# A change to a kernel

A Trainium2 kernel in raw Bass. Each change is traced through the code before it is run; then its result is given, and at the end why.

## The inputs

From the reference program:

~~~python
D_MODEL = 1024
BATCH = 1
SEQ = 1024
DEPTH = 1
HEAD_DIM = 64
MIX_WIDTH = D_MODEL
A_WIDTH = D_MODEL // 4
A_HEADS = A_WIDTH // HEAD_DIM
A_DK = HEAD_DIM
A_DV = HEAD_DIM
B_WIDTH = D_MODEL // 2
B_BLOCKS = B_WIDTH // HEAD_DIM
B_CONV = 4
LRU_C = 8.0
C_WIDTH = MIX_WIDTH - A_WIDTH - B_WIDTH
C_HEADS = C_WIDTH // HEAD_DIM
C_DV = HEAD_DIM
C_DK = C_DV // 2
C_GATE_RANK = 16
C_GATE_NORM = 16.0
CHUNK = 64
D_FF = 2688
FFN_CONV = 3
EPS = 1e-6
F_FLOOR = 1e-20
IN_SIZES = (A_HEADS * A_DK, A_HEADS * A_DK, A_HEADS * A_DV, A_HEADS * A_DV,
            B_WIDTH, B_WIDTH,
            C_HEADS * C_DK, C_HEADS * C_DK, C_WIDTH, C_WIDTH, C_GATE_RANK)
IN_SPLITS = tuple(int(s) for s in np.cumsum(IN_SIZES)[:-1])
IN_COLS = int(sum(IN_SIZES))
DEPTH_2 = 2
D_MIX = D_MODEL
DIFF_HEADS = D_MIX // 256
DIFF_QK_DIM = HEAD_DIM
DIFF_V_DIM = 2 * HEAD_DIM
DSA_HEADS = D_MIX // 256
DSA_DIM = HEAD_DIM
IDX_HEADS = D_MIX // 128
IDX_DIM = HEAD_DIM
FOX_HEADS = D_MIX // 256
def setup_inputs(seed=0):
    out = dict(first_inputs(seed))
    for name, value in second_inputs(seed + 1).items():
        if name != "x":
            out[name + "_2"] = value
    return out
def setup_inputs(seed=0):
    import zlib
    import numpy as np
    out = dict(_drawn_inputs(seed))
    spreads = {}
    factors = {'hgrn_norm': 3.836,
     'rg_b_a': 6.26,
     'rg_b_x': 4.231,
     'gla_b_gate': 4.09,
     'gla_norm': 3.833,
     'b_f_2': 64.0,
     'lam_q1_2': 4.803,
     'lam_k1_2': 7.592,
     'lam_q2_2': 3.426,
     'lam_k2_2': 3.443,
     'g_subln_2': 22.646}
    for name, (base, spread) in spreads.items():
        noise = np.random.default_rng([zlib.crc32(name.encode()), seed]).standard_normal(out[name].shape)
        drawn = base * np.exp(spread * noise) if base else spread * noise
        out[name] = jnp.asarray(drawn.astype(out[name].dtype))
    for name, factor in factors.items():
        out[name] = (out[name] * factor).astype(out[name].dtype)
    return out
~~~

## The kernel

This version passes the check below. Parts that the changes do not touch are left out, as marked.

~~~python
import math
from contextlib import ExitStack
import numpy as np
import concourse.bass as bass
from concourse import mybir
FP32 = mybir.dt.float32
FP32R = mybir.dt.float32r
BF16 = mybir.dt.bfloat16
INT32 = mybir.dt.int32
ACT = mybir.ActivationFunctionType
ALU = mybir.AluOpType
AX = mybir.AxisListType
P = 128
S = 1024
D = 1024
NT = S // P
KT = D // P
HALF = 512
# ... lines 19 to 43 left out
FIRST_AT = CONST_AT["level"][0]
# ... lines 45 to 80 left out
class Kit:
    def __init__(self, nc, ctx):
        self.nc, self.ctx = nc, ctx
        self.psum = ctx.enter_context(nc.psum_tensor("psum", [P, 8, HALF], FP32))
# ... lines 85 to 97 left out
    def pair(self, n):
        return self.psum[:, 2 * n:2 * n + 2, :].rearrange("p b n -> p (b n)")
# ... lines 100 to 106 left out
    def wait(self, n=None):
# ... lines 108 to 115 left out
def norm_stage(kit, tag, X, XT, ident, gain, bias=None, eps=EPS, keep=False, rest=None,
# ... lines 117 to 121 left out
    gain_in, squares, stats, root, rows, turned, copied, parted, dve_own = (
        kit.sem(f"{tag}_{n}") for n in ("gain_in", "squares", "stats", "root", "rows", "turned", "copied",
                                        "parted", "dve_own"))
    with ExitStack() as mem:
# ... lines 126 to 135 left out
        with nc.Block() as block:
# ... lines 137 to 154 left out
            def _(act):
# ... lines 156 to 158 left out
                            act.wait_ge(x_in[t], 16)
                        act.activation(junk[:, :], X[:, t, :], ACT.Square,
                                       accum_out=sums[:, t:t + 1]).then_inc(squares, 1)
                        act.wait_ge(squares, t + 1)
                act.wait_ge(stats, NT + 1 if layer else 1)
                src = mv[:, :, 1] if layer else sums[:, :]
                act.activation(dev[:, :], src, ACT.Sqrt, scale=1.0 if layer else 1.0 / D,
                               bias=eps_col[:, :]).then_inc(root, 1)
                for t in range(NT):
                    act.wait_ge(turned, t + 1)
                    act.activation(XT[:, :, t * P:(t + 1) * P],
                                   kit.pair(t % 2).rearrange("p (k n) -> p k n", k=KT),
                                   ACT.Copy).then_inc(copied, 1)
            @block.vector
            def _(dve):
                own = Own(dve, dve_own)
                if layer:
                    for t in range(NT):
                        for n in range(2):
                            own(dve.bn_stats(bn[:, t, n, :], X[:, t, n * HALF:(n + 1) * HALF]))
                        own.wait()
                        dve.bn_aggr(mv[:, t, :], bn[:, t, :, :]).then_inc(stats, 1)
                dve.memset(eps_col[:, :], eps).then_inc(stats, 1)
                dve.wait_ge(root, 1)
                own.then(dve.reciprocal(inv[:, :], dev[:, :]))
                dve.wait_ge(gain_in, 32 if layer else 16)
                def norm(t):
                    out = X[:, t, :] if keep else H[:, t % 2, :]
                    if not keep and t >= 2:
                        dve.wait_ge(turned, t - 1)
                    if layer:
                        own.then(dve.tensor_scalar(out, X[:, t, :], mv[:, t, 0:1], inv[:, t:t + 1],
                                                   ALU.subtract, ALU.mult))
                        own.then(dve.tensor_tensor(out, out, G[:, :], ALU.mult))
                        dve.tensor_tensor(out, out, B[:, :], ALU.add).then_inc(rows, 1)
                    else:
                        dve.scalar_tensor_tensor(out, X[:, t, :], inv[:, t:t + 1], G[:, :],
                                                 ALU.mult, ALU.mult).then_inc(rows, 1)
                for t in range(NT + 1):
                    if t < NT:
                        norm(t)
                    if rest is not None and t:
                        at = slice((t - 1) * P, t * P)
                        dve.wait_ge(copied, t)
                        dve.tensor_tensor(rest[:, :, at], kit.pair((t - 1) % 2).rearrange("p (k n) -> p k n", k=KT),
                                          XT[:, :, at].bitcast(FP32), ALU.subtract).then_inc(parted, 1)
            @block.tensor
            def _(pe):
                for t in range(NT):
                    src = X[:, t, :] if keep else H[:, t % 2, :]
                    pe.wait_ge(rows, t + 1)
                    if t >= 2:
                        pe.wait_ge(copied if rest is None else parted, t - 1)
                    for k in range(KT):
# ... lines 213 to 218 stand in the diff
    return pe.matmul(out, a2, b1, start=False, stop=stop)
class Wide:
    def __init__(self, width, take):
        self.width, self.take = width, take
class Unit:
    def __init__(self, width, by, take, store=None):
        self.width, self.by, self.take, self.store = width, by, take, store
def product_stage(kit, tag, XT, rest, items, units, slots=8, rope=None, place=None, rot_place=None, beside=None,
                  wides=()):
    nc = kit.nc
    n_pairs = 3 if rope else 4
    w_in = [kit.sem(f"{tag}_w_in{s}") for s in range(slots)]
    products, taken_act, taken_dve, act_own, dve_own, scaled, swapped = (
        kit.sem(f"{tag}_{n}") for n in ("products", "taken_act", "taken_dve", "act_own", "dve_own",
                                        "scaled", "swapped"))
    split, rounded, bank_done, wide_taken = (kit.sem(f"{tag}_{n}") for n in ("split", "rounded", "bank_done",
                                                                             "wide_taken"))
    PARTS = 2
    stores = [u for u, unit in enumerate(units) if unit.store]
    stored = [kit.sem(f"{tag}_stored{s}") for s in range(2)] if stores else []
    by_act = [u for u, unit in enumerate(units) if unit.by == "act"]
    by_dve = [u for u, unit in enumerate(units) if unit.by != "act"]
    ropes = [u for u, unit in enumerate(units) if unit.by == "rope"]
    with ExitStack() as mem:
        W = sbuf(nc, mem, f"{tag}_W", [P, slots, 1024]) if place is None else place
        W1 = sbuf(nc, mem, f"{tag}_W1", [P, PARTS, 1024], FP32R)
        W2 = sbuf(nc, mem, f"{tag}_W2", [P, PARTS, 1024], FP32R)
        if rope:
            cos, sin, swap = rope
            rot = sbuf(nc, mem, f"{tag}_rot", [P, 2, S]) if rot_place is None else rot_place
            straight = sbuf(nc, mem, f"{tag}_straight", [P, 2, S])
        with nc.Block() as block:
            def wait_taken(eng, u):
                if units[u].by == "act":
                    eng.wait_ge(taken_act, by_act.index(u) + 1)
                elif units[u].by == "rope":
                    eng.wait_ge(scaled, ropes.index(u) + 1)
                else:
                    eng.wait_ge(taken_dve, [v for v in by_dve if units[v].by == "dve"].index(u) + 1)
            @block.sync
            def _(sp):
                for i, (src, width) in enumerate(items):
                    if i >= slots:
                        sp.wait_ge(split, i - slots + 1)
                    dst = W[:, i % slots, 0:width]
                    if len(src.shape) == 3:
                        dst = dst.rearrange("p (a n) -> p a n", a=src.shape[1])
# ... lines 266 to 271 stand in the diff
                        pe.wait_ge(taken_dve, n)
                    for c in range(2):
                        last = pe.matmul(kit.pair(3)[:, c * HALF:(c + 1) * HALF], swap,
                                         rot[:, n % 2, c * HALF:(c + 1) * HALF], start=True, stop=True)
                    last.then_inc(swapped, 1)
                for u, unit in enumerate(units):
                    pe.wait_ge(split, u + 1)
                    if u >= n_pairs:
                        wait_taken(pe, u - n_pairs)
                    out = kit.pair(u % n_pairs)
                    m = unit.width
                    w1, w2 = (a[:, u % PARTS, 0:KT * m].rearrange("p (k m) -> p k m", k=KT)
                              for a in (W1, W2))
                    for c in range(2):
                        at = slice(c * HALF, (c + 1) * HALF)
                        for k in range(KT):
                            last = three_products(pe, out[0:m, at], w1[:, k, :], w2[:, k, :], XT[:, k, at],
                                                  rest[:, k, at], k == 0, k == KT - 1)
                    last.then_inc(products, 1)
                    if u - 1 in ropes:
                        swap_halves(ropes.index(u - 1))
                if len(units) - 1 in ropes:
                    swap_halves(len(ropes) - 1)
                if wides:
                    for u in range(max(0, len(units) - n_pairs), len(units)):
                        wait_taken(pe, u)
                    if ropes:
                        pe.wait_ge(taken_dve, len(by_dve))
                for n, wide in enumerate(wides):
                    for k in range(KT):
                        i = len(units) + n * KT + k
                        pe.wait_ge(split, i + 1)
                        for t in range(NT):
                            if k == 0 and n:
                                pe.wait_ge(wide_taken, NT * (n - 1) + t + 1)
                            at = slice(t * P, (t + 1) * P)
                            last = three_products(pe, kit.psum[:, t, 0:wide.width], XT[:, k, at], rest[:, k, at],
                                                  W1[:, i % PARTS, 0:wide.width], W2[:, i % PARTS, 0:wide.width],
                                                  k == 0, k == KT - 1)
                            if k == KT - 1 and t < NT - 1:
                                last.then_inc(bank_done, 1)
                        last.then_inc(products, 1)
            @block.scalar
            def _(act):
                own = Own(act, act_own)
                for n, u in enumerate(by_act):
                    if beside:
                        beside.count_on_act(act, BISECTIONS * (n + 1) // len(by_act))
                    act.wait_ge(products, u + 1)
                    if u in stores and stores.index(u) >= 2:
                        n = stores.index(u)
                        act.wait_ge(stored[n % 2], 16 * (n // 2))
                    units[u].take(act, kit.pair(u % n_pairs), own).then_inc(taken_act, 1)
                    if u in stores:
                        act.wait_ge(taken_act, by_act.index(u) + 1)
# ... lines 327 to 348 left out
            def _(dve):
# ... lines 350 to 353 left out
                def add_partner(n, dst, split):
                    dve.wait_ge(swapped, n + 1)
                    if split is None:
                        dve.tensor_tensor(dst, dst, kit.pair(3), ALU.add).then_inc(taken_dve, 1)
                        return
                    for i, tile in enumerate(split):
                        half = slice(64 * i, 64 * i + 64)
                        last = dve.tensor_tensor(tile[half, :], dst[half, :], kit.pair(3)[half, :], ALU.add)
                    last.then_inc(taken_dve, 1)
                for u in by_dve:
                    dve.wait_ge(products, u + 1)
                    out = kit.pair(u % n_pairs)
# ... lines 366 to 393 left out
def rglru_stage(kit, BX, BG, XT, spare, d):
    nc = kit.nc
    NB = 4
    params, blocks, zeroed, ready, conv, gates, sig, decay, root, gelu, own_d, own_a, done = (
        kit.sem(f"lru_{n}") for n in ("params", "blocks", "zeroed", "ready", "conv", "gates", "sig", "decay",
                                      "root", "gelu", "own_d", "own_a", "done"))
    with ExitStack() as mem:
# ... lines 401 to 407 left out
        with nc.Block() as block:
# ... lines 409 to 424 left out
            def _(dve):
# ... lines 426 to 465 left out
                for j in range(NB):
                    dve.wait_ge(root, j + 1)
# ... lines 468 to 473 left out
            def _(pe):
                pe.wait_ge(blocks, 16 * 4)
                for j in range(NB):
                    pe.wait_ge(conv, j + 1)
                    for n in range(2):
                        if j >= 2:
                            pe.wait_ge(sig, 2 * (j - 2) + n + 1)
                        for c in range(2):
                            last = pe.matmul(kit.pair(2 * n + j % 2)[:, c * HALF:(c + 1) * HALF],
                                             W[:, n, j, :], XC[:, j, c * HALF:(c + 1) * HALF],
# ... lines 484 to 486 left out
            def _(act):
# ... lines 488 to 491 left out
                for j in range(NB):
                    for n, dst in enumerate((R, GI)):
                        act.wait_ge(gates, 2 * j + n + 1)
                        act.activation(dst[:, j, :], kit.pair(2 * n + j % 2), ACT.Sigmoid,
# ... lines 496 to 507 left out
                for j in range(NB):
                    act.wait_ge(ready, 4 + j)
                    act.activation(TH[:, j, :], TH[:, j, :], ACT.Sqrt).then_inc(root, 1)
def gate_prep_stage(kit, AF, AK, CLR, LF, spare, d):
# ... lines 512 to 514 left out
    with ExitStack() as mem:
# ... lines 516 to 519 left out
        with nc.Block() as block:
# ... lines 521 to 529 left out
            def _(pe):
                pe.wait_ge(params, 48)
                for c in range(2):
                    last = pe.matmul(kit.pair(0)[:, c * HALF:(c + 1) * HALF], UP[:, :],
                                     CLR[:, c * HALF:(c + 1) * HALF], start=True, stop=True)
                last.then_inc(low, 1)
            @block.scalar
            def _(act):
# ... lines 538 to 541 left out
                act.activation(E, kit.pair(0), ACT.Abs, bias=par[:, 2:3]).then_inc(own_a, 1)
# ... lines 543 to 551 left out
            def _(dve):
# ... lines 553 to 567 left out
                own.then(dve.tensor_scalar(Y, kit.pair(0), par[:, 2:3], 0.0, ALU.add, ALU.min))
# ... lines 569 to 574 left out
def gla_stage(kit, Q, K, LF, VA, VC, O, XT, X, spare, ident, level, heads, keep):
# ... lines 576 to 585 left out
    with ExitStack() as mem:
# ... lines 587 to 599 left out
        with nc.Block() as block:
# ... lines 601 to 607 left out
            def _(dve):
# ... lines 609 to 613 left out
                for p, (first, dk) in enumerate(PASS_ROWS):
# ... lines 615 to 661 left out
                    for c in range(NT):
# ... lines 663 to 666 left out
                        bank = kit.pair(step % 2)
# ... lines 668 to 696 left out
            def _(act):
                own = Own(act, own_a)
                for p in range(NP):
                    g = tile_of[p]
                    if p == 0 or tile_of[p - 1] != g:
# ... lines 702 to 713 left out
                        for c in range(2):
                            act.wait_ge(kt_done, 2 * g + c + 1)
                            act.activation(KLT[:, c * HALF:(c + 1) * HALF], kit.psum[:, 4 + c, :], ACT.Copy
# ... lines 717 to 722 left out
            def _(pe):
                def scores(p, c):
# ... lines 725 to 727 left out
                    bank = kit.pair(step % 2)
# ... lines 729 to 768 left out
def head_norm_stage(kit, tag, O, parts, heads, width, gains, eps, copies, ident, scale=None, silu=True, also=()):
    nc = kit.nc
    also_in = kit.sem(f"{tag}_also_in")
    gain_in, sq, root, gated, sums, rows, turned, copied, own_d = (
        kit.sem(f"{tag}_{n}") for n in ("gain_in", "sq", "root", "gated", "sums", "rows", "turned", "copied",
                                        "own_d"))
    W = heads * width
    with ExitStack() as mem:
# ... lines 777 to 780 left out
        with nc.Block() as block:
# ... lines 782 to 792 left out
            def _(act):
# ... lines 794 to 798 left out
                act.activation(ss, ss, ACT.Sqrt, scale=1.0 / width, bias=eps_col).then_inc(root, 1)
# ... lines 800 to 802 left out
                for t in range(NT):
                    act.wait_ge(turned, t + 1)
                    for n, (_, dst) in enumerate(copies):
                        ins = act.activation(dst[:, t * P:(t + 1) * P],
                                             kit.pair(t % 2)[:, n * P:(n + 1) * P], ACT.Copy)
                    ins.then_inc(copied, 1)
            @block.vector
            def _(dve):
                own = Own(dve, own_d)
                own(dve.memset(eps_col, eps))
                own.wait()
                dve.wait_ge(gain_in, 16 * len(gains))
                if scale is not None:
                    own.then(dve.tensor_scalar(G, G, scale, None, ALU.mult))
                for t in range(NT):
                    dve.wait_ge(sq, t + 1)
                    dve.tensor_reduce(ss[:, t, :], SQ[:, t % 2, :].rearrange("p (h w) -> p h w", h=heads),
                                      AX.X, ALU.add).then_inc(sums, 1)
                dve.wait_ge(root, 1)
                own.then(dve.reciprocal(ss, ss))
                if silu:
                    dve.wait_ge(gated, len(parts))
                for t in range(NT):
                    o = O[:, t, 0:W].rearrange("p (h w) -> p h w", h=heads)
                    own.then(dve.tensor_tensor(o, o, ss[:, t, :].unsqueeze(2).to_broadcast([P, heads, width]),
                                               ALU.mult))
                    own.then(dve.tensor_tensor(O[:, t, 0:W], O[:, t, 0:W], G, ALU.mult))
                    for n, (at, w, gate) in enumerate(parts):
                        ins = dve.tensor_tensor(O[:, t, at:at + w], O[:, t, at:at + w], gate[:, t, :], ALU.mult)
                    ins.then_inc(rows, 1)
            @block.tensor
            def _(pe):
                for t in range(NT):
                    pe.wait_ge(rows, t + 1)
                    if t >= 2:
                        pe.wait_ge(copied, t - 1)
                    for n, (c, _) in enumerate(copies):
                        last = pe.transpose(kit.pair(t % 2)[:, n * P:(n + 1) * P],
                                            O[:, t, c * P:(c + 1) * P], ident)
                    last.then_inc(turned, 1)
def residual_stage(kit, tag, tiles, w_view, X, alpha, chunk):
    nc = kit.nc
    K = len(tiles)
    n_chunks = D // chunk
    w_in = [kit.sem(f"{tag}_w_in{s}") for s in range(2)]
    products, added = kit.sem(f"{tag}_products"), kit.sem(f"{tag}_added")
    with ExitStack() as mem:
        W = sbuf(nc, mem, f"{tag}_W", [P, 2, K, chunk])
        with nc.Block() as block:
            @block.sync
            def _(sp):
                for c in range(n_chunks):
                    if c >= 2:
                        sp.wait_ge(products, NT * (c - 1))
                    sp.dma_start(W[:, c % 2, :, :], w_view[:, :, c * chunk:(c + 1) * chunk]
# ... lines 858 to 863 stand in the diff
                        n = c * NT + t
                        if n >= 8:
                            pe.wait_ge(added, n - 7)
                        for k in range(K):
                            last = pe.matmul(kit.psum[:, n % 8, 0:chunk], tiles[k][:, t * P:(t + 1) * P],
                                             W[:, c % 2, k, :], start=k == 0, stop=k == K - 1)
                        last.then_inc(products, 1)
            @block.vector
            def _(dve):
                for n in range(n_chunks * NT):
                    c, t = divmod(n, NT)
                    dve.wait_ge(products, n + 1)
                    x = X[:, t, c * chunk:(c + 1) * chunk]
                    dve.scalar_tensor_tensor(x, x, alpha, kit.psum[:, n % 8, 0:chunk], ALU.mult, ALU.add
                                             ).then_inc(added, 1)
def ffn_stage(kit, XT, REST, X, d):
    nc = kit.nc
    GROUP = 7
    GROUPS = FT // GROUP
    RAW, SLOTS = 4, 2
    ITEMS = 4 * GROUP
    w_in = [kit.sem(f"ffn_w_in{s}") for s in range(RAW)]
    begun = kit.sem("ffn_begun")
    params, padded, split, rounded, used, banks, gate_out, conv, gelu, val_out, parts, added, own_d = (
        kit.sem(f"ffn_{n}") for n in ("params", "padded", "split", "rounded", "used", "banks", "gate_out", "conv",
                                      "gelu", "val_out", "parts", "added", "own_d"))
    SPLIT_CREDIT, USED_CREDIT, CONV_CREDIT, PARTS_CREDIT, ADDED_CREDIT = RAW, SLOTS, 2, 2, 1
    BANKS = 2 * (NT - 1)
    def width(i):
        return KT * P if i < 2 * GROUP else HALF
    with ExitStack() as mem:
        W = sbuf(nc, mem, "ffn_W", [P, RAW, KT * P])
        W1 = sbuf(nc, mem, "ffn_W1", [P, SLOTS, KT * P], FP32R)
        W2 = sbuf(nc, mem, "ffn_W2", [P, SLOTS, KT * P], FP32R)
        PR1 = sbuf(nc, mem, "ffn_PR1", [P, GROUP, S], FP32R)
        PR2 = sbuf(nc, mem, "ffn_PR2", [P, GROUP, S], FP32R)
        par = sbuf(nc, mem, "ffn_par", [P, 4, GROUP])
        G = sbuf(nc, mem, "ffn_G", [P, 2, 2 + S])
        Y = sbuf(nc, mem, "ffn_Y", [P, 2, S])
        with nc.Block() as block:
            @block.sync
            def _(sp):
                with sp.Fori(0, GROUPS) as g:
                    sp.wait_ge(conv, GROUP * g + CONV_CREDIT)
                    sp.dma_start(par.rearrange("p n f -> p (n f)"), d["ffn_par"][g]).then_inc(params, 16)
                    for i in range(ITEMS):
                        sp.wait_ge(split, ITEMS * g + (i + 1))
                        if i < 2 * GROUP:
                            src = d["ffn_w_val" if i % 2 else "ffn_w_gate"][GROUP * g + i // 2]
                        else:
                            c, j = divmod(i - 2 * GROUP, GROUP)
                            src = d["ffn_w_down"][GROUP * g + j][:, c * HALF:(c + 1) * HALF]
                        sp.dma_start(W[:, i % RAW, 0:width(i)], src).then_inc(w_in[i % RAW], 16)
            @block.gpsimd
# ... lines 918 to 929 left out
            def _(pe):
                def wait_weights(g, i):
                    pe.wait_ge(split, ITEMS * g + (i + 1 + SPLIT_CREDIT))
                def product(g, i, pair):
                    wait_weights(g, i)
                    w1, w2 = (a[:, i % SLOTS, :].rearrange("p (k m) -> p k m", k=KT) for a in (W1, W2))
                    for c in range(2):
                        for k in range(KT):
                            at = slice(c * HALF, (c + 1) * HALF)
                            last = three_products(pe, kit.pair(pair)[:, at], w1[:, k, :], w2[:, k, :], XT[:, k, at],
# ... lines 940 to 942 left out
                with pe.Fori(0, GROUPS) as g:
# ... lines 944 to 953 left out
                    for c in range(2):
                        for j in range(GROUP):
# ... lines 956 to 959 left out
                            for n, t in enumerate((0, 1, 2, 3, 6, 7, 4, 5)):
# ... lines 961 to 965 left out
                                last = three_products(pe, kit.psum[:, t, :], PR1[:, j, at], PR2[:, j, at],
                                                      W1[:, i % SLOTS, 0:HALF], W2[:, i % SLOTS, 0:HALF],
# ... lines 968 to 972 left out
            def _(act):
# ... lines 974 to 977 left out
                with act.Fori(0, GROUPS) as g:
                    for j in range(GROUP):
                        act.wait_ge(used, ITEMS * g + (2 * j + 1 + USED_CREDIT))
                        act.wait_ge(conv, GROUP * g + (j - 1 + CONV_CREDIT + (j == 0)))
                        act.activation(G[:, j % 2, 2:2 + S], kit.pair(j % 2), ACT.Copy).then_inc(gate_out, 1)
# ... lines 983 to 986 left out
            def _(dve):
# ... lines 988 to 996 left out
                def finish(g, j, own):
# ... lines 998 to 1000 left out
                    dve.tensor_tensor(y, y, kit.pair(2 + j % 2), ALU.mult).then_inc(val_out, 1)
# ... lines 1002 to 1009 left out
                with dve.Fori(0, GROUPS) as g:
# ... lines 1011 to 1018 left out
                    for c in range(2):
                        for n, t in enumerate((0, 1, 2, 3, 6, 7, 4, 5)):
# ... lines 1021 to 1024 left out
                            x = X[:, t, c * HALF:(c + 1) * HALF]
                            dve.tensor_tensor(x, x, kit.psum[:, t, :], ALU.add).then_inc(added, 1)
def first_block(kit, ctx, residual, C, d):
# ... lines 1028 to 1036 left out
    with mix:
# ... lines 1038 to 1050 left out
        items += [(d["w_in_tok"][k * P:(k + 1) * P, c * HALF:(c + 1) * HALF], HALF)
# ... lines 1052 to 1058 left out
        wides = [Wide(HALF, lambda act, bank, t, dst=dst: act.activation(dst[:, t, :], bank, ACT.Copy))
# ... lines 1060 to 1102 left out
def index_stage(kit, IQ, IW, IS, AM, causal):
# ... lines 1104 to 1107 left out
    with ExitStack() as mem:
        R = sbuf(nc, mem, "ix_R", [P, SLOTS, S])
        with nc.Block() as block:
            @block.tensor
            def _(pe):
                for t in range(NT):
                    n = P * (t + 1)
                    for h in range(H):
# ... lines 1116 to 1118 left out
                        for c in range(0, n, HALF):
                            e = min(n, c + HALF)
                            last = pe.matmul(kit.pair(j % SLOTS)[:, c:e], IQ[:, h // 2, t * P:(t + 1) * P],
# ... lines 1122 to 1124 left out
            def _(act):
                for j in range(NT * H):
# ... lines 1127 to 1130 left out
                    act.activation(R[:, j % SLOTS, 0:n], kit.pair(j % SLOTS)[:, 0:n], ACT.Relu).then_inc(bent, 1)
# ... lines 1132 to 1234 left out
def attend_stage(kit, tag, heads, q, k, v, dv, O, out_at, ident, identb, mask, masked_all, decay=None,
# ... lines 1236 to 1246 left out
    scored, greatest, exped, ready, turned, taken_a, taken_v, summed, out, own_d = (
        kit.sem(f"{tag}_{n}") for n in ("scored", "greatest", "exped", "ready", "turned", "taken_a", "taken_v",
                                        "summed", "out", "own_d"))
    def groups_of(j):
        return [g for g, (jj, _, _) in enumerate(groups) if jj == j]
    with ExitStack() as mem:
# ... lines 1253 to 1257 left out
        with nc.Block() as block:
            @block.tensor
            def _(pe):
                def scores(j):
                    t, h = jobs[j]
                    n = P * (t + 1)
                    for m in range(maps):
# ... lines 1265 to 1267 left out
                        for c in range(0, n, HALF):
                            e = min(n, c + HALF)
                            dst = kit.pair(i % 2)
# ... lines 1271 to 1293 left out
                def weigh(j):
# ... lines 1295 to 1304 left out
                    last.then_inc(summed, 1)
# ... lines 1306 to 1312 left out
            def take_group(eng, g, sem, copy):
                j, b0, b1 = groups[g]
                eng.wait_ge(turned, g + 1)
                if j >= 2:
                    eng.wait_ge(summed, j - 1)
# ... lines 1318 to 1320 left out
            def _(act):
                for j in range(J + LAG):
                    if j < J:
# ... lines 1324 to 1326 left out
                        for m in range(maps):
                            i = j * maps + m
                            act.wait_ge(greatest, i + 1)
                            act.activation(PR[:, j % RING, m, 0:n], kit.pair(i % 2)[:, 0:n], ACT.Exp,
# ... lines 1331 to 1337 left out
            def _(dve):
                own = Own(dve, own_d)
                def maxima(j):
                    n = P * (jobs[j][0] + 1)
                    for m in range(maps):
                        i = j * maps + m
                        dve.wait_ge(scored, i + 1)
                        dve.tensor_reduce(nmax[:, j, m:m + 1], kit.pair(i % 2)[:, 0:n], AX.X, ALU.max,
# ... lines 1346 to 1357 left out
                def result(j):
                    t, h = jobs[j]
                    at = out_at + h * dv
                    dve.wait_ge(summed, j + 1)
# ... lines 1362 to 1432 left out
def finish_stage(kit, tag, OD, OS, GATE, w_out, XD, XT, REST, g_subln, keep_scale, ln_g, ln_b, ident):
# ... lines 1434 to 1441 left out
    (gains, sq, summed, root, inverse, scaled, turned, mixed, products, stats, ln_root, rows, ln_turned,
     copied, own_d) = (kit.sem(f"{tag}_{n}") for n in (
         "gains", "sq", "summed", "root", "inverse", "scaled", "turned", "mixed", "products", "stats",
         "ln_root", "rows", "ln_turned", "copied", "own_d"))
    with ExitStack() as mem:
# ... lines 1447 to 1460 left out
        with nc.Block() as block:
            @block.sync
            def _(sp):
# ... lines 1464 to 1471 left out
                for c in range(2):
                    sp.dma_start(W[:, :, c * HALF:(c + 1) * HALF], w_out[:, :, c * HALF:(c + 1) * HALF]
# ... lines 1474 to 1495 left out
            def _(act):
                for t in range(NT):
                    if t >= 2:
                        act.wait_ge(summed, t - 1)
                    act.activation(SQ[:, t % 2, :], OD[:, t, :], ACT.Square).then_inc(sq, 1)
                act.wait_ge(summed, NT + 1)
                act.activation(ss, ss, ACT.Sqrt, scale=1.0 / P, bias=eps[:, 0:1]).then_inc(root, 1)
# ... lines 1503 to 1508 left out
                for t in range(NT):
# ... lines 1510 to 1512 left out
                    act.activation(XT[:, :, t * P:(t + 1) * P],
                                   kit.pair(1).rearrange("p (k n) -> p k n", k=KT), ACT.Copy).then_inc(copied, 1)
            @block.vector
            def _(dve):
# ... lines 1517 to 1519 left out
                for t in range(NT):
                    dve.wait_ge(sq, t + 1)
                    dve.tensor_reduce(ss[:, t, :], SQ[:, t % 2, :].rearrange("p (h w) -> p h w", h=H),
                                      AX.X, ALU.add).then_inc(summed, 1)
                dve.sem_inc(summed, 1)
                dve.wait_ge(gains, 48)
                own.then(dve.tensor_scalar(gain, gain, keep_scale, None, ALU.mult))
                dve.wait_ge(root, 1)
                dve.reciprocal(ss, ss).then_inc(inverse, 1)
                def gate(t):
                    dve.wait_ge(gate_in[t % 2], 16 * (t // 2 + 1))
                    dve.wait_ge(turned, t + 1)
                    psum = kit.pair(0).rearrange("p (k n) -> p k n", k=KT)
                    if t >= 2:
                        dve.wait_ge(products, t - 1)
                    dve.scalar_tensor_tensor(XM[:, t % 2, 0:H, :], psum[:, 0:H, :], gain, GT[:, t % 2, 0:H, :],
                                             ALU.mult, ALU.mult)
                    dve.tensor_tensor(XM[:, t % 2, H:, :], psum[:, H:, :], GT[:, t % 2, H:, :], ALU.mult
                                      ).then_inc(mixed, 1)
                gate(0)
                def part(t):
                    at = slice(t * P, (t + 1) * P)
                    dve.wait_ge(copied, t + 1)
                    dve.tensor_tensor(REST[:, :, at], kit.pair(1).rearrange("p (k n) -> p k n", k=KT),
                                      XT[:, :, at].bitcast(FP32), ALU.subtract).then_inc(parted, 1)
                for t in range(NT):
                    if t + 1 < NT:
                        gate(t + 1)
                    if t >= 2:
                        part(t - 2)
                    x = X[:, t % XS, :]
                    dve.wait_ge(x_in[t % XS], 16 * (t // XS + 1))
                    dve.wait_ge(products, t + 1)
                    own.then(dve.scalar_tensor_tensor(x, x, ALPHA, kit.pair(2 + t % 2), ALU.mult, ALU.add))
                    for n in range(2):
                        own(dve.bn_stats(bn[:, n, :], x[:, n * HALF:(n + 1) * HALF]))
                    own.wait()
                    dve.bn_aggr(mv[:, t, :], bn).then_inc(stats, 1)
                    dve.wait_ge(ln_root, t + 1)
                    own.then(dve.reciprocal(inv[:, t:t + 1], dev[:, t:t + 1]))
                    own.then(dve.tensor_scalar(x, x, mv[:, t, 0:1], inv[:, t:t + 1], ALU.subtract, ALU.mult))
                    own.then(dve.tensor_tensor(x, x, G, ALU.mult))
                    dve.tensor_tensor(x, x, B, ALU.add).then_inc(rows, 1)
                part(NT - 2)
                part(NT - 1)
            @block.tensor
            def _(pe):
                def turn(t):
                    pe.wait_ge(scaled, t + 1)
                    if t:
                        pe.wait_ge(mixed, t)
                    for k in range(KT):
                        O = OD if k < H else OS
                        last = pe.transpose(kit.pair(0)[:, k * P:(k + 1) * P],
                                            O[:, t, k % H * P:(k % H + 1) * P], ident)
                    last.then_inc(turned, 1)
                def turn_norm(t):
                    pe.wait_ge(rows, t + 1)
                    if t:
                        pe.wait_ge(parted, t)
# ... lines 1580 to 1586 stand in the diff
                    else:
                        pe.wait_ge(mixed, NT)
                    if t >= 2:
                        pe.wait_ge(rows, t - 1)
                    for c in range(2):
                        if t == 0:
                            pe.wait_ge(w_in[c], 16)
                        for k in range(KT):
                            last = pe.matmul(kit.pair(2 + t % 2)[:, c * HALF:(c + 1) * HALF],
                                             XM[:, t % 2, k, :], W[:, k, c * HALF:(c + 1) * HALF],
                                             start=k == 0, stop=k == KT - 1)
                    last.then_inc(products, 1)
                    if t:
                        turn_norm(t - 1)
                turn_norm(NT - 1)
def rows_of(w, c, e):
    return [(w[k * P:(k + 1) * P, c:e], e - c) for k in range(KT)]
def layer(kit, l, XD, XT, REST, C, cos, sin, LAM, OM, GATE, d):
    nc = kit.nc
    ident, causal, swap = C("ident"), C("causal"), C("swap")
    pick = C("pick").rearrange("p (h n) -> p h n", h=4)
    w_feat, w_tok = d["w2_feat"][l], d["w2_tok"][l]
    attn, ends = ExitStack(), ExitStack()
    flat = OM.rearrange("p h n -> p (h n)")
    OD, OS = (OM[:, n, :].rearrange("p (t n) -> p t n", t=NT) for n in range(2))
    with attn:
        identb = sbuf(nc, attn, "identb", [P, P], BF16)
        causalb = sbuf(nc, attn, "causalb", [P, P], BF16)
        early = ExitStack()
        SQ = sbuf(nc, early, "SQ", [P, 4, S])
        VS = sbuf(nc, early, "VS", [P, NT, 328])
        FB = sbuf(nc, early, "FB", [P, S], BF16)
        pickb = sbuf(nc, early, "pickb", [P, 4, P], BF16)
        AM = sbuf(nc, early, "AM", [P, NT])
        MB = sbuf(nc, early, "MB", [P, KEYS], BF16)
        index = ExitStack()
        IW = sbuf(nc, index, "IW", [P, NT, 8])
        FF = sbuf(nc, index, "FF", [4, S])
        IQ = sbuf(nc, index, "IQ", [P, 6, S])
        items = [(w_feat[m], S) for m in range(8)] + [(d["w2_ff"][l], KT * 4)]
        items += rows_of(w_tok, 0, 328)
        dst = [SQ[:, 0, :], SQ[:, 1, :], None] + [IQ[:, j, :] for j in range(4)] + [None]
        split = {2: (SQ[:, 2, :], SQ[:, 3, :]), 7: (IQ[:, 4, :], IQ[:, 5, :])}
        units = []
        def take_keys(pair):
            def take(act, psum, own):
                act.activation(FQ[0:64, 2 + 2 * pair, :], psum[0:64, :], ACT.Copy)
                return act.activation(FQ[64:P, 3 + 2 * pair, :], psum[64:P, :], ACT.Copy)
            return take
        for m in range(8):
            units.append(Unit(P, "rope", (dst[m], QK_SCALE if m < 2 else 1.0, split.get(m))))
        units.append(Unit(4, "act", copy_into(FF, rows=4)))
        wides = [Wide(328, lambda act, bank, t: act.activation(VS[:, t, :], bank, ACT.Copy))]
        clear_stage(kit, "za", [t[64 * (1 - i % 2):64 * (2 - i % 2), :] for i, t in enumerate(
# ... lines 1641 to 1652 left out
        with ExitStack() as mem:
# ... lines 1654 to 1657 left out
            items = [(w_feat[8 + m], S) for m in range(12)] + rows_of(w_tok, 328, 840)
            units = [Unit(P, "act", copy_into(FQ[:, m, :], scale=QK_SCALE)) for m in range(2)]
            units += [Unit(P, "act", take_keys(m)) for m in range(2)]
            units += [Unit(P, "act",
                           lambda act, psum, own, m=m: act.activation(staged[m % 2], psum, ACT.Silu),
                           store=(GATE[:, m, :], staged[m % 2])) for m in range(KT)]
            wides = [Wide(HALF, lambda act, bank, t: act.activation(DV[:, t, :], bank, ACT.Copy))]
            product_stage(kit, "tk", XT, REST, items, units, slots=1, beside=topk, wides=wides)
        attend_stage(kit, "sp", 4, lambda h, m, t: SQ[:, h // 2, t * P:(t + 1) * P],
                     lambda h, m, c, e: SQ[:, 2 + h % 2, c:e], lambda h, b: VS[:, b, 0:P], 64, OS, 0,
                     ident, identb, lambda t, c, e: MB[:, keys_at(t) + c:keys_at(t) + e], True)
        attend_stage(kit, "fg", 4, lambda h, m, t: FQ[:, h // 2, t * P:(t + 1) * P],
                     lambda h, m, c, e: FQ[:, 2 + h, c:e],
                     lambda h, b: VS[:, b, 72 + P * (h // 2):200 + P * (h // 2)], 64, OS, 256, ident, identb,
                     lambda t, c, e: causalb, False,
                     v_at=lambda h: 64 * (h % 2),
                     decay=lambda h, c, e: (pickb[:, h, :], FB[:, c:e]))
        early.close()
        DQ = sbuf(nc, late, "DQ", [P, 12, S])
        items = [(w_feat[20 + m], S) for m in range(8)]
        units = [Unit(P, "rope", (DQ[:, m, :], QK_SCALE, None)) for m in range(4)]
        units += [Unit(P, "rope", (None, 1.0, (DQ[:, 2 * m - 4, :], DQ[:, 2 * m - 3, :])))
                  for m in range(4, 8)]
        clear_stage(kit, "zd", [DQ[64 * (1 - m % 2):64 * (2 - m % 2), 4 + m, :] for m in range(8)])
        lent = flat[:, 0:4 * S].rearrange("p (s n) -> p s n", n=S)
        product_stage(kit, "pd", XT, REST, items, units, slots=2, rope=(cos, sin, swap),
                      place=lent[:, 0:2, :], rot_place=lent[:, 2:4, :])
        attend_stage(kit, "df", 4, lambda h, m, t: DQ[:, h, t * P:(t + 1) * P],
                     lambda h, m, c, e: DQ[:, 4 + 2 * h + m, c:e],
                     lambda h, b: DV[:, b, 128 * h:128 * h + 128], 128, OD, 0, ident, identb,
                     lambda t, c, e: causalb, False, minus_lam=LAM[:, 0:1])
        late.close()
    ends.close()
    finish_stage(kit, "fin", OD, OS, GATE, d["w_out_2"][l].rearrange("(k p) n -> p k n", p=P), XD, XT, REST,
                 d["g_subln_2"][l], LAM[:, 1:2], d["ln_g_2"][l], d["ln_b_2"][l], ident)
def second_block(kit, X, residual, XD, XT, REST, C, d):
    nc = kit.nc
    with ExitStack() as mem:
        ROPE = sbuf(nc, mem, "ROPE", [P, 2 * S])
        LAM = sbuf(nc, mem, "LAM", [P, 2])
        OM = sbuf(nc, mem, "OM2", [P, 2, NT * HALF])
        GATE = nc.dram_tensor("GATE", (P, KT, S), FP32).ap()
        norm_stage(kit, "finalnorm", X, XT, C("ident"), d["norm_final"], keep=True, rest=REST, store=XD,
                   also=[(ROPE, d["constants"][:, ROPE_AT:ROPE_AT + 2 * S])])
        residual.close()
        kit.clear_semaphores()
        with nc.Fori(0, DEPTH_2) as l:
            layer(kit, l, XD, XT, REST, C, ROPE[:, 0:S], ROPE[:, S:2 * S], LAM, OM, GATE, d)
            kit.clear_semaphores()
def build(nc, d, out):
    ctx = ExitStack()
    with ctx:
        kit = Kit(nc, ctx)
        CONST = sbuf(nc, ctx, "CONST", [P, FIRST_AT])
# ... lines 1712 to 1717 stand in the diff
            def _(sp):
                sp.dma_start(CONST[:, :], d["constants"][:, 0:FIRST_AT]).then_inc(loaded, 16)
                sp.wait_ge(loaded, 16)
        residual = ExitStack()
        X, H1, H2 = first_block(kit, ctx, residual, C, d)
        second_block(kit, X, residual, out, H1, H2, C, d)
def _feature_tiles(w):
    k, n = w.shape
    return np.ascontiguousarray(w.reshape(k // P, P, n // P, P).transpose(2, 1, 0, 3)).reshape(n // P, P, k)
def _narrow_tile(w):
    k, m = w.shape
    return np.ascontiguousarray(w.reshape(k // P, P, m).transpose(1, 0, 2)).reshape(P, -1)
def layout(inputs):
    a = {n: np.asarray(v) for n, v in inputs.items()}
    d = {"x": a["x"][0], "constants": constants()}
    for n in ("norm_mix", "hgrn_lower_bounds", "hgrn_norm", "rg_conv_w", "rg_conv_b", "rg_w_a", "rg_b_a",
              "rg_w_x", "rg_b_x", "rg_lambda", "gla_w_gate_up", "gla_b_gate", "gla_norm", "w_out", "norm_ffn"):
        d[n] = a[n][0]
    d["norm_final"] = a["norm_final"]
    at = np.cumsum([0, 256, 256, 256, 256, 512, 512, 128, 128, 256, 256, 16])
    aq, af, ai, ag, bx, bg, cq, ck, cv, cg, lr = [a["w_in"][0][:, at[n]:at[n + 1]] for n in range(11)]
    d["w_in_feat"] = _feature_tiles(np.concatenate([aq, af, bx, bg, cq, ck], 1))
    d["w_in_lr"] = _narrow_tile(lr)
    d["w_in_tok"] = np.concatenate([ai, ag, cv, cg], 1)
    d["ffn_w_gate"] = _feature_tiles(a["ffn_w_gate"][0])
    d["ffn_w_val"] = _feature_tiles(a["ffn_w_val"][0])
    d["ffn_w_down"] = a["ffn_w_down"][0].reshape(FT, P, D)
    d["ffn_par"] = np.concatenate([a["ffn_conv_w"][0], a["ffn_conv_b"]], 0).reshape(
        4, FT // 7, 7, P).transpose(1, 3, 0, 2).reshape(FT // 7, P, 28)
    at = np.cumsum([0, 512, 512, 512, 256, 64, 64, 512, 64, 8, 256, 256, 256, 4, 1024])
    feats, toks, narrow = [], [], []
    for l in range(DEPTH_2):
        dq, dk, dv, sq, sk, sv, iq, ik, iw, fq, fk, fv, ff, gate = [
            a["w_in_2"][l][:, at[n]:at[n + 1]] for n in range(14)]
        feats.append(_feature_tiles(np.concatenate([sq, sk, sk, iq, ik, ik, fq, fk,
                                                      gate, dq, dk], 1)))
        toks.append(np.concatenate([sv, iw, fv, dv], 1))
        narrow.append(_narrow_tile(ff))
    d["w2_feat"], d["w2_tok"], d["w2_ff"] = np.stack(feats), np.stack(toks), np.stack(narrow)
    for n in ("b_f", "lam_q1", "lam_k1", "lam_q2", "lam_k2", "g_subln", "w_out", "ln_g", "ln_b"):
        d[n + "_2"] = a[n + "_2"]
    init = [0.8 - 0.6 * math.exp(-0.3 * l) for l in range(DEPTH_2)]
    d["lam_init"] = np.array([[i, 1.0 - i] for i in init], np.float32)
    return {n: np.ascontiguousarray(v) for n, v in d.items()}
def kernel(**inputs):
    import concourse.bacc as _bacc
    from concourse.bass_utils import run_bass_kernel_spmd as _run
    nc = _bacc.Bacc("TRN2", target_bir_lowering=False, num_devices=1)
    arrays = {f"in_{n}": v for n, v in layout(inputs).items()}
    d = {n[3:]: nc.dram_tensor(n, v.shape, mybir.dt.from_np(v.dtype), kind="ExternalInput").ap()
         for n, v in arrays.items()}
    out = nc.dram_tensor("out_x", (S, D), FP32, kind="ExternalOutput").ap()
    build(nc, d, out)
    r = _run(nc, [arrays], core_ids=[0])
    return r.results[0]["out_x"].reshape(1, S, D)
~~~

## The check

Each version is built for the chip and then run in the instruction-level simulator with its race detector on. The run must end, and the outputs must be finite and agree with the reference within bounds. A version can fail by a data race, a semaphore race, a deadlock, NaN or inf, wrong values, a read of memory that it has not written, or a refusal by the build. The simulator fills memory that was never written with NaN and refuses most reads of bytes that still belong to an earlier tile. The race detector takes semaphore waits and drains, with what follows from them, as order. Queue order serves between TensorE's matmuls and transposes, except in the row-tile case below; on another engine it does not order a compute instruction's write after an earlier compute instruction's read, whatever the distance. It also counts as data races, when nothing orders them, two engines on one PSUM bank and 32-partition quadrant, reads included; two matmuls from different row tiles of one tiling mode into one bank and quadrant; and two Pool instructions in which different Q7 cores both read or both write the same 16 partitions, the cores being counted from each operand's start partition. A wait on an engine's compute instruction covers its earlier compute instructions. Most reads of SBUF or PSUM bytes last written under another tensor's name are refused, padding included.

## Change 1, to the kernel above

~~~diff
--- before.py
+++ after.py
@@ -213,6 +213,9 @@
                         last = pe.transpose(kit.pair(t % 2)[:, k * P:(k + 1) * P],
                                             src[:, k * P:(k + 1) * P], ident)
                     last.then_inc(turned, 1)
+def spin(kit, pe, pair, times):
+    for n in range(times):
+        pe.matmul(kit.pair(pair)[:, 0:HALF], kit.spin[:, 0:P], kit.spin[:, 2 * P:2 * P + HALF], start=True, stop=True)
 def three_products(pe, out, a1, a2, b1, b2, start, stop):
     pe.matmul(out, a1, b1, start=start, stop=False)
     pe.matmul(out, a1, b2, start=False, stop=False)
@@ -266,6 +269,7 @@
                     sp.dma_start(dst, src).then_inc(w_in[i % slots], 16)
             @block.tensor
             def _(pe):
+                spin(kit, pe, 2, 4)
                 def swap_halves(n):
                     pe.wait_ge(scaled, n + 1)
                     if n >= 1:
@@ -858,6 +862,7 @@
                                  ).then_inc(w_in[c % 2], 16)
             @block.tensor
             def _(pe):
+                spin(kit, pe, 0, 4)
                 for c in range(n_chunks):
                     pe.wait_ge(w_in[c % 2], 16 * (c // 2 + 1))
                     for t in range(NT):
@@ -1580,7 +1585,10 @@
                     for k in range(KT):
                         last = pe.transpose(kit.pair(1)[:, k * P:(k + 1) * P], X[:, t % XS, k * P:(k + 1) * P], ident)
                     last.then_inc(ln_turned, 1)
+                pe.wait_ge(root, 1)
+                spin(kit, pe, 3, 6)
                 turn(0)
+                spin(kit, pe, 3, 2)
                 for t in range(NT):
                     if t + 1 < NT:
                         turn(t + 1)
@@ -1712,6 +1720,7 @@
         def C(name):
             at, width = CONST_AT[name]
             return CONST[:, at:at + width]
+        kit.spin = CONST
         loaded = kit.sem("loaded")
         with nc.Block() as block:
             @block.sync
~~~

### Trace

1. The hunks, in order:
   - New `spin`: fp32 matmuls into `kit.pair(pair)[:, 0:HALF]`, i.e. bank 2*pair on all 128 partitions. They read `kit.spin` columns 0:128 and 256:768.
   - `product_stage` PE queue: four into pair 2, bank 4, before anything else.
   - `residual_stage` PE queue: four into pair 0, bank 0, before the first `w_in` wait.
   - `finish_stage` PE queue: a wait `root >= 1`, six into pair 3 (bank 6), `turn(0)`, two more into bank 6.
   - `build`: `kit.spin = CONST`.

2. Are the operands legal and inside the tensor? The stationary operand is [128,128] and the moving one [128,512], both in SBUF and fp32. The output is 512 fp32 values, 2048 bytes, exactly one bank. `CONST` has `FIRST_AT` columns, and that table is left out. `C(name)` slices `CONST`, however, and the printed code takes ident, causal, swap and pick through it. ident is a 128-wide transpose operand, `causalb` is [P, P], and swap is the stationary operand for a 128-partition output. pick is split into h=4 and `pickb` is [P, 4, P], so 512. Together that is 128*3 + 512 = 896 columns if they are distinct, above 768. In bounds on that evidence.

3. Who writes those columns, and when? `sp.dma_start(CONST[:, :], d["constants"][:, 0:FIRST_AT]).then_inc(loaded, 16)`, then `sp.wait_ge(loaded, 16)` in its own Block. `kit.spin` is assigned before `first_block` is called, and the reads use the same tensor name. Does PE stay behind the load? It relies on the Block boundary. That boundary is a real join in this code: `norm_stage` ends with ACT writing `XT` under `copied`, and the next stage's PE reads `XT` without waiting on `copied`. No printed line rewrites `CONST`. Closed.

4. `product_stage`: might bank 4 still be read by an earlier stage? The new writes come before `pe.wait_ge(split, u + 1)`, earlier than any old write to pair 2. Only the Block boundary protects them. `residual_stage` depends on the same boundary: its first matmul into bank 0 waited only on a weight DMA, although the preceding `head_norm_stage` has ACT read pair 0. The boundary therefore covers completed reads on other engines.

5. Inside `product_stage`, with rope (`n_pairs` 3), unit 0 uses banks 0-1, unit 1 banks 2-3, unit 2 banks 4-5; swap uses 6-7. Without rope, unit 2 again uses pair 2. The first printed consumer of pair 2 waits `products >= 3`, incremented by unit 2's last matmul. The Trainium skill's TensorE page has MATMULs completing in program order, so the four spins are finished by then. Middle trip u=5 with rope reuses pair 2 after `wait_taken(pe, 2)`; the last trip is likewise unchanged. `spin` adds no increment, so `products`, `bank_done` and `swapped` keep their counts. The wides wait for units to be taken and start after all units.

6. Can spin data leak into a sum? Unit 2 begins with k=0 and `start=True` in each column half. By the Trainium skill's PSUM page that clears the bank's bits in the written quadrants and overwrites the outputs. The spin group is itself closed before that group starts. No value leaks, including for the width-4 unit, which reads only its own rows.

7. `residual_stage`: spins write bank 0, then n=0 writes bank 0 with `start=k == 0`. DVE reads bank 0 only after `products >= 1`, incremented by n=0's last matmul. n=7 uses bank 7; n=8 returns to bank 0 after `added >= 1`. The last n likewise waits `added >= n-7`. Nothing reads bank 0 during the spins.

8. `finish_stage`: can the new wait deadlock? ACT increments `root` after `summed >= NT + 1 = 9`. DVE gives eight increments from the reductions plus `dve.sem_inc(summed, 1)`, before waiting for `gains` or `root`. The squares wait only on `summed`. None of this needs PE, so `root` reaches 1. The printed increment is single, and DVE already waits for the same value. PE's wait precedes its own Block end, and `kit.clear_semaphores()` follows the stage, so the second layer starts from 0.

9. Does bank 6 collide there? `turn(0)` writes pair 0; DVE's `gate` reads pair 0; `turn_norm` and ACT use pair 1. Product t=0 uses pair 2, banks 4-5. Pair 3 is first used by t=1 with `start=k == 0`, and DVE reads it after `products >= 2`. At t=7 it again waits `rows >= 6`. The two spins after `turn(0)` may overlap DVE's reading of banks 0-1, which are different banks. Closed.

10. Different row tiles? Each spin contracts over all 128 partitions, as do the neighbouring products, swap and transposes. No small row tile adjoins them.

11. No fault was found. The riskiest access is the early bank 4 write in `product_stage`. The Block boundary orders it after old readers, and unit 2's in-order `products` increment orders it before new ones. The omitted constant table leaves a small doubt. The forecast is a pass.

Verdict before the run: it passes the check (chance of passing: 94 in 100).

### Result

The version passed the check. It also gave the right result on a Trainium2 chip.

## Why change 1 passed

A near version failed with a semaphore race:

~~~text
SemaphoreRace: PE (I-14694) waits for semaphore $150 fin_summed >= 8, which can be met by DVE (I-14488) (incremented it to 1), DVE (I-14490) (incremented it to 2), DVE (I-14492) (incremented it to 3), DVE (I-14494) (incremented it to 4), DVE (I-14496) (incremented it to 5), DVE (I-14498) (incremented it to 6), DVE (I-14500) (incremented it to 7), DVE (I-14502) (incremented it to 8) and also by DVE (I-14488) (incremented it to 1), DVE (I-14490) (incremented it to 2), DVE (I-14492) (incremented it to 3), DVE (I-14494) (incremented it to 4), DVE (I-14496) (incremented it to 5), DVE (I-14498) (incremented it to 6), DVE (I-14500) (incremented it to 7), DVE (I-14503) (incremented it to 9): on hard [cut]
~~~

From that version to this one:

~~~diff
--- before.py
+++ after.py
@@ -1586,5 +1586,5 @@
                         last = pe.transpose(kit.pair(1)[:, k * P:(k + 1) * P], X[:, t % XS, k * P:(k + 1) * P], ident)
                     last.then_inc(ln_turned, 1)
-                pe.wait_ge(summed, NT)
+                pe.wait_ge(root, 1)
                 spin(kit, pe, 3, 6)
                 turn(0)
~~~

The easiest place to break is the new wait in `finish_stage`. DVE raises `summed` eight times on `tensor_reduce` completions and once with `dve.sem_inc(summed, 1)`. The Trainium skill's PSUM page states the rule: a sequencer instruction waits only for earlier ones to be dispatched, so its increment can land while the last reduction still runs. A count of 8 can therefore mean eight reductions, or seven reductions plus the `sem_inc`. The near version's `pe.wait_ge(summed, NT)` asked for 8, and its message names both sets: one ends with I-14502, the other has seven increments and I-14503.

This version waits `pe.wait_ge(root, 1)`. ACT posts the printed `root` increment on the `ACT.Sqrt` after `act.wait_ge(summed, NT + 1)`. That is 9, all nine printed increments, so only one set can meet it; `root` then has one source.

ACT's own `act.wait_ge(summed, t - 1)`, at most 6, is safe: the `sem_inc` stands behind `dve.wait_ge(sq, t + 1)` at t = 7, and the Square that raises `sq` to 8 follows that wait on ACT.

The spins write banks 4, 0 and 6. The next user of each is a later matmul on the same PE queue with `start` true, and each reader waits for that matmul's `products`.

The trace in hindsight. Step 8 decided the forecast: `root` needs nothing from PE, and "The printed increment is single". It counted eight reductions plus `dve.sem_inc(summed, 1)` but did not say that the two kinds can land out of order, which is why waiting on `root` is sound where waiting on `summed` for 8 is not. Step 11 instead named the bank 4 write as the riskiest access, so the central risk was closed only in part.

Step 2 rested on the left-out constant table, inferring at least 896 columns; the pass settles that the `spin` reads stay in bounds in the simulator. Steps 3 and 4 inferred the join at a Block boundary from other stages, and the stage order in `first_block` is left out; the pass fits that inference. The chip result is reported separately and was right.

To carry over. When a new wait is put on a semaphore that both engine completions and a `sem_inc` raise, check whether the count can be met with the `sem_inc` in place of the last completion; wait for the full total, or on a semaphore posted after it.
